# A change to a kernel

A Trainium2 kernel in raw Bass. Each change is traced through the code before it is run; then its result is given, and at the end why.

## The inputs

From the reference program:

~~~python
D_MODEL = 2048
BATCH = 1
SEQ = 256
DEPTH = 2
GRID_W = 64
CTX_LEN = 256
Q_BLOCK = 128
ROPE_THETA = 10000.0
EPS = 1e-6
ALPHA = (2 * DEPTH) ** 0.25
BETA = (8 * DEPTH) ** -0.25
N_EVEN = (DEPTH + 1) // 2
N_ODD = DEPTH // 2
CONV_WIDTH = D_MODEL // 2
CONV_SIZE = 3
MLA_HEADS = D_MODEL // 256
MLA_Q_RANK = 512
MLA_KV_RANK = 512
MLA_NOPE = 128
MLA_ROPE = 64
MLA_V = 128
MIX_EVEN = CONV_WIDTH + MLA_HEADS * MLA_V
EVEN_IN = 3 * CONV_WIDTH + MLA_Q_RANK + MLA_KV_RANK + MLA_ROPE + MIX_EVEN
GQA_HEAD_DIM = 128
GQA_HEADS = D_MODEL // GQA_HEAD_DIM
GQA_KV_HEADS = GQA_HEADS // 4
GQA_GROUP = GQA_HEADS // GQA_KV_HEADS
MIX_ODD = GQA_HEADS * GQA_HEAD_DIM
ODD_IN = MIX_ODD + 2 * GQA_KV_HEADS * GQA_HEAD_DIM + MIX_ODD
DEPTH_2 = 1
W_BRANCH = D_MODEL // 2
N_BRANCH = 3
NA_HEADS = 16
NA_HEAD_DIM = W_BRANCH // NA_HEADS
NA_WIN_H = 8
NA_WIN_W = 16
POOL_WINDOWS = (2, 4, 8, 16)
POOL_GROUPS = len(POOL_WINDOWS)
POOL_GROUP_DIM = W_BRANCH // POOL_GROUPS
RWKV_LORA = 64
def setup_inputs(seed=0):
    out = dict(first_inputs(seed))
    for name, value in second_inputs(seed + 1).items():
        if name != "x":
            out[name + "_2"] = value
    return out
def setup_inputs(seed=0):
    import zlib
    import numpy as np
    out = dict(_drawn_inputs(seed))
    spreads = {}
    factors = {'ctx': 8.0,
     'c_ctx': 4.717,
     'b_mod': 8.0,
     'a_q_norm': 8.0,
     'a_w_qb': 8.0,
     'a_kv_norm': 8.0,
     'a_w_kvb': 4.69,
     'c_w_in': 3.213,
     'c_q_norm': 8.0,
     'c_k_norm': 8.0,
     'c_w_out': 3.177,
     'norm_g_2': 3.87,
     'b_mod_2': 3.977,
     'na_rpb_2': 200.0,
     'pool_scale_2': 14.931,
     'rw_w2_2': 8.0,
     'rw_k_k_2': 128.843,
     'rw_k_a_2': 4.744,
     'rw_lnx_g_2': 64.0,
     'rw_lnx_b_2': 200.0}
    for name, (base, spread) in spreads.items():
        noise = np.random.default_rng([zlib.crc32(name.encode()), seed]).standard_normal(out[name].shape)
        drawn = base * np.exp(spread * noise) if base else spread * noise
        out[name] = jnp.asarray(drawn.astype(out[name].dtype))
    for name, factor in factors.items():
        out[name] = (out[name] * factor).astype(out[name].dtype)
    return out
~~~

## The kernel

This version passes the check below. Parts that the changes do not touch are left out, as marked.

~~~python
import math
from contextlib import ExitStack
import concourse.bass as bass
from concourse import mybir
F32 = mybir.dt.float32
ALU = mybir.AluOpType
ACT = mybir.ActivationFunctionType
AX = mybir.AxisListType.X
ds = bass.ds
P = 128
D = 2048
SEQ = 256
# ... lines 13 to 26 left out
HG = 4
N_LEVELS = 5
# ... lines 29 to 31 left out
    for dst, src in pairs:
# ... lines 33 to 39 left out
class FirstMods:
    def __init__(self, nc, st, name, w, x_sources, vectors):
        self.nc, self.name = nc, name
        self.src = w.rearrange("(p k) n -> p k n", p=P)
# ... lines 44 to 60 left out
        for n, src in enumerate(self.x_sources):
# ... lines 62 to 66 left out
    def run(self, ident, cond_tile, turned, cols, norm_cols, load_next, wait_zeros):
        nc, name = self.nc, self.name
        NX, half = len(self.x), self.n_chunks // 2
        n_groups = NX * KD // 4
        x_of = turned.rearrange("p (k t) -> p k t", k=KD)
        with ExitStack() as st:
# ... lines 73 to 121 left out
            def _(v):
# ... lines 123 to 132 left out
                for g in range(0, n_groups, 2):
                    v.wait_ge(x_turned, g + 1)
                    to, ps = x_group(g)
# ... lines 136 to 151 left out
            def _(act):
                for g in range(1, n_groups, 2):
                    act.wait_ge(x_turned, g + 1)
                    to, ps = x_group(g)
# ... lines 156 to 175 left out
def rotate_heads(nc, name, items, cos_sin, gains=None, buffers=None, wait_source=None):
# ... lines 177 to 179 left out
    def make(st):
# ... lines 181 to 190 left out
        half = st.enter_context(nc.sbuf_tensor(f"{name}_half", [P, hmax], F32))
# ... lines 192 to 264 left out
def rotate_beside(nc, name, items, cos_sin, gains, waits):
    d, hmax = 128, max(i[1] for i in items)
    def make(st, rows_t, affine, gate, wait_copies):
# ... lines 268 to 273 left out
        half = st.enter_context(nc.sbuf_tensor(f"{name}_half", [P, hmax], F32))
# ... lines 275 to 381 left out
def attention(nc, name, ident, loops, heads, q_tiles, parts, q_src, k_src, v_src, dv, out,
# ... lines 383 to 395 left out
    with ExitStack() as st:
# ... lines 397 to 408 left out
        ps = [st.enter_context(nc.psum_tensor(f"{name}_ps{b}", [P, NCH], F32)) for b in range(8)]
# ... lines 410 to 587 left out
    def __init__(self, nc, st, name, cond, chunks, n_buffers, n_pieces, n_acc=2):
        self.cond, self.chunks, self.NB, self.NP, self.KP, self.NA = cond, chunks, n_buffers, n_pieces, KD // n_pieces, n_acc
# ... lines 590 to 631 left out
class ModRows:
    def __init__(self, nc, st, name, ident, jobs, n_cols_jobs, banks, turned_rows, part):
# ... lines 634 to 639 left out
        self.made, self.summed, self.copied, self.rows_loaded, self.added, self.turned, self.taken = [
            nc.alloc_semaphore(f"{name}_{s}") for s in ("made", "summed", "copied", "rows_loaded", "added", "turned", "taken")]
# ... lines 642 to 650 left out
        src = self.jobs[j][0]
# ... lines 652 to 674 left out
    def turn(self, pe):
        pe.wait_ge(self.added, 1)
        pe.wait_ge(self.copied, 4 * (len(self.jobs) - 1))
        for n in range(len(self.turned_rows)):
            pe.transpose(self.banks[2 + n][:, 0:64], self.a[n][:, :], self.ident[:64, :64]).then_inc(self.turned, 1)
# ... lines 680 to 683 left out
    def take(self, v):
# ... lines 685 to 689 left out
        for n, (rows, biases, out, factor) in enumerate(self.turned_rows):
            v.wait_ge(self.turned, n + 1)
            src = self.banks[2 + n][:, 0:64].rearrange("p (c x) -> p c x", c=2)
            to = out.rearrange("p (c x) -> p c x", c=2)
# ... lines 694 to 711 left out
NH, HD = 16, 64
# ... lines 713 to 726 left out
class KeyNorm:
    def __init__(self, nc, st, name):
        self.stat = st.enter_context(nc.sbuf_tensor(f"{name}_stat", [P, 4, NH], F32))
        self.half = st.enter_context(nc.sbuf_tensor(f"{name}_half", [P, NH], F32))
# ... lines 731 to 832 left out
class Store:
    def __init__(self, nc, st, jobs, n_slots):
# ... lines 835 to 845 left out
        self.quarter_read, self.tile_done, self.piece_read, self.piece_made = [
            nc.alloc_semaphore(f"store_{s}") for s in ("quarter_read", "tile_done", "piece_read", "piece_made")]
# ... lines 848 to 907 left out
    def quarter(self, i):
        return self.slot[i % self.NS]
class Outlet:
    def __init__(self, nc, st):
        self.stage = [st.enter_context(nc.sbuf_tensor(f"outlet_stage{n}", [P, NCH], F32)) for n in range(4)]
# ... lines 913 to 927 left out
class Ring:
    def __init__(self, nc, st, name, store, jobs, n_banks, forms=None):
# ... lines 930 to 936 left out
        self.bank = [st.enter_context(nc.psum_tensor(f"{name}_ps{b}", [P, NCH], F32)) for b in range(n_banks)]
# ... lines 938 to 957 left out
        product, n, j = self.claims[m - self.NB]
        if product == "tile":
            wait_tile_taken(self.first[n] + j)
        elif product in (1, 5):
# ... lines 962 to 970 left out
    def units(self, pe, n):
# ... lines 972 to 974 left out
        for q in range(4):
            i = self.store.load_of[self.base + n] + q
            self.store.wait_quarter(pe, i)
            for j, tb in enumerate(tbs):
                out = self.out(self.first[n] + j)
                for k in range(kq):
                    lhs = act_tile(q * kq + k, tb)
                    if len(tbs) == 1:
                        to, first, last = self.thirds(out)[(q * kq + k) % 3], q * kq + k < 3, q * kq + k >= KT - 3
                    else:
                        to, first, last = out, q == 0 and k == 0, q == 3 and k == kq - 1
# ... lines 986 to 1006 left out
        for product in PAIR_ORDER:
# ... lines 1008 to 1027 left out
    def make_form(self, v, n, form):
# ... lines 1029 to 1032 left out
        earlier = [x for x in range(n) if self.pair[x]]
        for piece in range(store.pieces(m)):
# ... lines 1035 to 1037 left out
            made = self.forms(n)[half][:, ks, :width]
            if form == 1:
                store.wait_quarter(v, load + half)
                store.wait_quarter(v, load + 2 + half)
                if earlier:
                    old = self.base + earlier[-1]
                    same = store.pieces(old) == store.pieces(m)
# ... lines 1045 to 1089 left out
        before = sum(len(job[1]) * (job[0].shape[0] // P) for job in self.jobs[:n])
# ... lines 1091 to 1103 left out
class PairInputs:
    STEPS = (5, 6, 3, 7)
    def __init__(self, nc, name, buffer, sum_buffer, KT, T, low, high, sum_low, sum_high):
        self.buffer, self.sum_buffer, self.KT, self.T = buffer, sum_buffer, KT, T
        self.low, self.high, self.sum_low, self.sum_high = low, high, sum_low, sum_high
        self.made = nc.alloc_semaphore(f"{name}_made") if name else None
# ... lines 1110 to 1113 left out
        buffer, half, tbs = {1: (self.buffer, 0, self.low), 2: (self.buffer, 1, self.low), 4: (self.buffer, 1, self.high),
                             5: (self.sum_buffer, 0, self.sum_low), 6: (self.sum_buffer, 1, self.sum_low),
                             7: (self.sum_buffer, 0, self.sum_high), 3: (self.sum_buffer, 1, self.sum_high)}[product]
# ... lines 1117 to 1136 left out
        if self.made is not None and product in self.STEPS:
# ... lines 1138 to 1200 left out
def project(nc, name, store, outlet, act_tile, projections, side, n_banks=8):
    with ExitStack() as st:
# ... lines 1203 to 1205 left out
        thirds = [[st.enter_context(nc.sbuf_tensor(f"{name}_third{n}{r}", [2, NCH], F32)) for r in range(3)]
# ... lines 1207 to 1245 left out
def out_norm_pairs(nc, name, store, outlet, ident, mixed, mixed_buffer, rows_t, turned_in, spare, w_out, x_src, x_dst, gate_rows, gate_bias,
                   gain, bias, scale, shift, projections, side, rms=False):
    with ExitStack() as st:
# ... lines 1249 to 1272 left out
        stat, stage = [sb(f"stat{tb}", [P, 24]) for tb in range(4)], outlet.stage
        n_out = [0 if n < NO else 4 * len(job[1][0]) if is_pair[n] else len(job[1]) for n, job in enumerate(jobs)]
        out_of = [outlet.taken + sum(n_out[:n]) for n in range(len(jobs))]
        before = outlet.take(sum(n_out))
        tp = [st.enter_context(nc.psum_tensor(f"{name}_tp{b}", [P, NCH], F32)) for b in range(4)]
        (pe_done, dve_done, act_done, vec_loaded, gate_made, centred, squared, varied, rooted, turned) = [
            nc.alloc_semaphore(f"{name}_{s}") for s in (
# ... lines 1280 to 1285 left out
        order = []
# ... lines 1287 to 1334 left out
        def after(eng, who, *item):
            eng.wait_ge(sem_of[who], place[who, item])
# ... lines 1337 to 1374 left out
            def turn(what, tb):
                if what == "turn":
                    after(pe, "dve", "rms" if rms else "norm", tb)
                i = uses.index((what, tb))
                if i:
                    after(pe, "dve", *uses[i - 1])
                    after(pe, "act", *uses[i - 1])
                src = turn_source(tb) if what == "turn" else z[tb]
                for b in range(4):
                    for k in range(4 * b, 4 * b + 4):
                        mm = pe.transpose(tp[b][:, (k % 4) * P:(k % 4 + 1) * P], src[:, k * P:(k + 1) * P], ident)
                    mm.then_inc(turned, 1)
# ... lines 1387 to 1399 left out
        def _(v):
# ... lines 1401 to 1415 left out
            def sum_(what, n):
# ... lines 1417 to 1434 left out
                v.scalar_tensor_tensor(zt(tb)[:, cols[c]], zt(tb)[:, cols[c]], ALPHA, y, ALU.mult, ALU.add,
                                       accum_out=stat[tb][:, c:c + 1]).then_inc(dve_done, 1)
# ... lines 1437 to 1450 left out
            def norm(tb):
# ... lines 1452 to 1464 left out
                v.scalar_tensor_tensor(zt(tb)[:, :], zt(tb)[:, :], s[:, 13:14], affine[:, 1, :], ALU.mult,
                                       ALU.add).then_inc(dve_done, 1)
            def rms_(tb):
# ... lines 1468 to 1477 left out
                v.tensor_scalar(turn_source(tb)[:, :], zt(tb)[:, :], s[:, 21:22], None, ALU.mult).then_inc(dve_done, 1)
            def mixed_(tb):
# ... lines 1480 to 1482 left out
                last.then_inc(dve_done, 1)
            def turn(tb):
                for b in (0, 2):
                    v.wait_ge(turned, n_turned("turn", tb) + b + 1)
                    for k in range(4 * b, 4 * b + 4):
                        last = v.tensor_scalar(inner_tile(k, tb), tp[b][:, (k % 4) * P:(k % 4 + 1) * P],
                                               scale(k, tb), shift(k, tb), ALU.mult, ALU.add)
                last.then_inc(dve_done, 1)
# ... lines 1491 to 1517 left out
        def _(act):
# ... lines 1519 to 1523 left out
            def norm(tb):
# ... lines 1525 to 1530 left out
                act.sem_inc(squared, 1)
                act.wait_ge(varied, norms.index(("norm", tb)) + 1)
                act.activation(s[:, 12:13], s[:, 7:8], ACT.Sqrt).then_inc(rooted, 1)
            def rms_(tb):
# ... lines 1535 to 1543 left out
                act.sem_inc(squared, 1)
# ... lines 1545 to 1551 left out
            def turn(tb):
                if turns.index(tb) == 0:
                    act.wait_ge(gate_made, 1)
                for b in (1, 3):
                    act.wait_ge(turned, n_turned("turn", tb) + b + 1)
                    for k in range(4 * b, 4 * b + 4):
                        last = act.activation(inner_tile(k, tb), tp[b][:, (k % 4) * P:(k % 4 + 1) * P], ACT.Identity,
                                              bias=shift(k, tb), scale=scale(k, tb))
                last.then_inc(act_done, 1)
# ... lines 1561 to 1618 left out
def features_and_project(nc, name, store, outlet, ident, proj, I, C, rw, act_tile, projections, mix, pool_w, pool_scale, pooled_to):
    feat, bonus = rw["feat"], rw["bonus"]
    G, GD, HALF = 4, W // 4, W // 2
    with ExitStack() as st:
# ... lines 1623 to 1636 left out
        ps = [st.enter_context(nc.psum_tensor(f"{name}_ps{b}", [P, HALF], F32)) for b in range(4)]
# ... lines 1638 to 1640 left out
        (lora_w_loaded, vec_loaded, sums_loaded, lora_turned, lora_ready, pre_done, pre_biased, gates_ready, sums_done, exps_ready,
         feats_done, pool_loaded, scale_loaded, pooled, diffed, mapped, scaled, pool_stored, copied) = [
            nc.alloc_semaphore(f"{name}_{s}") for s in (
# ... lines 1644 to 1651 left out
        chunks = (slice(0, HD), slice(HD, P))
# ... lines 1653 to 1661 left out
        order, left = [], n_units
# ... lines 1663 to 1693 left out
        def _(pe):
# ... lines 1695 to 1734 left out
            def products():
# ... lines 1736 to 1740 left out
            run = {"lora": lora_, "pre": pre, "sums": sums_, "pool": pool_, "map": map_}
# ... lines 1742 to 1748 left out
        def _(v):
            v.wait_ge(vec_loaded, 16 * len(vecs))
            def add_biases(i):
# ... lines 1752 to 1757 left out
                v.sem_inc(pre_biased, 1)
            def features(i):
# ... lines 1760 to 1799 left out
                v.sem_inc(feats_done, 1)
# ... lines 1801 to 1813 left out
        def _(act):
            def lora_(n):
# ... lines 1816 to 1819 left out
                act.sem_inc(lora_ready, 1)
            def pre(i):
# ... lines 1822 to 1825 left out
                act.sem_inc(gates_ready, 1)
            def sums_(i):
# ... lines 1828 to 1842 left out
                act.sem_inc(exps_ready, 1)
# ... lines 1844 to 1855 left out
            run = {"lora": lora_, "pre": pre, "sums": sums_, "pool": pool_, "copy": copy}
# ... lines 1857 to 1925 left out
def latents_and_project(nc, name, store, outlet, ident, sources, scale, projections, side, sources_of):
    WL, KL = 512, 4
    with ExitStack() as st:
        def sb(n, shape):
            return st.enter_context(nc.sbuf_tensor(f"{name}_{n}", shape, F32))
        turned = sb("turned", [P, 8 * WL])
# ... lines 1932 to 1944 left out
        order, done = [("turn", n) for n in range(4)], 0
# ... lines 1946 to 1956 left out
        def _(pe):
            def turn(n):
                pe.wait_ge(scaled, n + 1)
                if n >= 4:
                    pe.wait_ge(taken, n - 3)
                for k in range(KL):
                    mm = pe.transpose(tp[n % 4][:, k * P:(k + 1) * P], x[n][:, k * P:(k + 1) * P], ident)
                mm.then_inc(filled, 1)
            def products():
# ... lines 1966 to 2027 left out
def attend_and_project(nc, name, store, outlet, ident, plan, scale, dv, act_tile, projections, lead, last_source, first=None,
                       mod_jobs=None, rows_t=None, conv_src=None, inputs=None):
    with ExitStack() as st:
# ... lines 2031 to 2045 left out
        (filled, turn_copied, scored, maxed, exped, p_copied, summed, scaled, zeroed, masked, mask_loaded, copied, gated,
         conv_loaded) = [
            nc.alloc_semaphore(f"{name}_{s}") for s in (
# ... lines 2049 to 2064 left out
        order, left = [], sum(job_units)
# ... lines 2066 to 2162 left out
        made = [item[1:] for item in act_order if item[0] == "result"]
# ... lines 2164 to 2172 left out
        def _(pe):
# ... lines 2174 to 2178 left out
            def turn(item):
                n, i = item[1:]
                if i == 0:
                    pe.wait_ge(loaded[n % plan.slots], load_count(n))
                if rows and (n, i) == (0, 0):
                    rows.wait_banks(pe)
                bank = bank_for(item)
                for j, src in enumerate(turns[n][i].sources):
                    mm = pe.transpose(bank[:turns[n][i].width, j * P:(j + 1) * P], src, ident)
                mm.then_inc(filled, 1)
# ... lines 2189 to 2212 left out
            def products():
# ... lines 2214 to 2238 left out
        def _(v):
# ... lines 2240 to 2246 left out
            v.sem_inc(zeroed, 1)
            def turn(item):
                n, i = item[1:]
                m = use_of[item]
                v.wait_ge(filled, m + 1)
                for dst, at, cols in turns[n][i].targets:
                    last = v.tensor_scalar(dst, tp[m % 2][at, cols], turns[n][i].factor, None, ALU.mult)
                last.then_inc(turn_copied, 1)
# ... lines 2255 to 2297 left out
            def gate_result(key):
                what, n = key
                chunk, tb = place_of(key)
                v.wait_ge(copied, made.index(key) + 1)
# ... lines 2302 to 2342 left out
        def _(act):
# ... lines 2344 to 2376 left out
            def result(what, n):
# ... lines 2378 to 2381 left out
                if not plan.gated:
                    act.wait_ge(copied, made.index((what, n)) + 1)
# ... lines 2384 to 2407 left out
        def _(pool):
# ... lines 2409 to 2415 left out
            def mask(n):
# ... lines 2417 to 2421 left out
                for a in plan.biases(n):
                    last = pool.tensor_tensor(a, a, plan.mask, ALU.add)
# ... lines 2424 to 2551 left out
class Stream:
    def __init__(self, nc, st, name, store, outlet, act_tile, projections):
# ... lines 2554 to 2558 left out
        self.ps = [st.enter_context(nc.psum_tensor(f"{name}_ps{r}", [P, NCH], F32)) for r in range(2)]
# ... lines 2560 to 2601 left out
        act.activation(self.stage(t), self.stage(t), func or ACT.Copy).then_inc(self.evicted, 1)
        act.wait_ge(self.evicted, t + 1)
        self.outlet.store(act, self.out_of + t, dst(tbs[j]))
def rwkv_scan(nc, name, store, outlet, ident, C, rw, act_tile, projections, yo, y_stored):
    feat, scan = rw["feat"], rw["scan"]
    GW = HG * HD
# ... lines 2608 to 2614 stand in the diff
        at, akt, rbt, rkt = [sb(n, [P, HG, HD]) for n in ("at", "akt", "rbt", "rkt")]
        lt = sb("lt", [P, N_LEVELS, HG, HD])
        tm, tmt, y1 = sb("tm", [P, HG, HD]), sb("tmt", [P, HG, HD]), sb("y1", [P, HG, HD])
        tz = sb("tz", [P, HG, P])
        pm, m0, q = sb("pm", [P, HG, HD]), sb("m0", [P, HG, HD]), sb("q", [P, HG, HD])
        dg, m = sb("dg", [P, HG, HD]), sb("m", [P, HG, HD])
        ps = [st.enter_context(nc.psum_tensor(f"{name}_ps{d}", [P, 3, NCH], F32)) for d in range(2)]
        tables = nc.alloc_semaphore(f"{name}_tables")
        raw_loaded = [[nc.alloc_semaphore(f"{name}_raw_loaded{d}{s}") for s in range(2)] for d in range(2)]
        pe_done, dve_done, act_done, pool_done = [
            [nc.alloc_semaphore(f"{name}_{s}{d}") for d in range(2)] for s in ("pe_done", "dve_done", "act_done", "pool_done")]
        gemm_side = Stream(nc, st, f"{name}_g", store, outlet, act_tile, projections)
        block = st.enter_context(nc.Block(no_gpsimd_drain=True))
        groups = NH // HG
        steps = [([2, 3, 0, 1][s], [3, 2, 1, 0][s], s >= 2) for s in range(4)]
        rounds = [(g, s) for g in range(groups) for s in range(4)]
        levels = range(1, N_LEVELS + 1)
        def stages(eng, lat):
# ... lines 2633 to 2641 stand in the diff
        def after(eng, d, who, g, s, stage):
            n = sum(len(stages(who, x[2])) for x in steps[:s]) + stages(who, steps[s][2]).index(stage) + 1
            eng.wait_ge(sem_of[who][d], g * total[who] + n)
        visits = [(g, s, stage, d) for g, s in rounds for stage in stages("pe", steps[s][2]) for d in range(2)]
        visit_of = {v: i for i, v in enumerate(visits)}
        n_units, lead = len(gemm_side.tiles) * KD, 20
        share = {"products": 6, "av": 3, "half": 1}
        room = [0]
        for g, s, stage, d in visits[::2]:
            room.append(room[-1] + share.get(stage.rstrip("12345"), 2))
        def units_by(i):
            return lead + (n_units - lead) * room[i // 2] // room[-1]
        def tiles_by(i):
            return units_by(i) // KD
        def mask(d, i):
            return masks[:, d, i, :].unsqueeze(1).broadcast_to([P, HG, HD])
        def quarter(d, b, o):
            return ps[d][:, b, o * GW:(o + 1) * GW].rearrange("p (h c) -> p h c", c=HD)
        chunks = [slice(0, HD), slice(HD, P)]
        def product(d, o):
            return ps[d][:, 0:2, o * P:(o + 1) * P].rearrange("p e (a c) -> p e a c", c=HD)
        def crossed(d, b, o):
            return ps[d][:, b:b + 2, o * P:(o + 1) * P].rearrange("p e (a c) -> p e a c", c=HD)
        def by_parity(t):
            return t.rearrange("p (a e) c -> p e a c", e=2)
        def mask_by_parity(d, i):
# ... lines 2668 to 2676 stand in the diff
        def _(sp):
            for c in chunks:
                sp.dma_start(masks[c, :, :, :], C["masks"][:, :, c, c].rearrange("d i s t -> s d i t")).then_inc(tables, 16)
                sp.dma_start(eye2[c, :], C["ident"][c, c]).then_inc(tables, 16)
            def load(n, piece):
# ... lines 2682 to 2705 left out
        def _(pe):
            def head(t, h, j):
                b = 64 * (h % 2)
                return t[b:b + 64, 2 * j + h // 2, :]
            def turned(d, g, s, lat):
                loaded(pe, d, g, s)
                if (g, s) != (0, 0):
                    g0, s0 = rounds[4 * g + s - 1]
                    after(pe, d, "dve", g0, s0, "m2")
                    after(pe, d, "act", g0, s0, "y" if steps[s0][2] else "outer")
                for j, f in enumerate((F_A, F_B, F_K, F_R)[:4 if lat else 3]):
                    for p in range(2):
# ... lines 2718 to 2729 stand in the diff
                    for to in range(2):
                        mm = pe.matmul(quarter(d, 2, 0)[chunks[to], h // 2, :], head(ft[d], h, x)[:, chunks[1 - to]],
                                       head(ft[d], h, y)[:, chunks[1 - to]], start=True, stop=True)
                return mm
            by_quadrant = [(h, c, where) for hp in range(0, HG, 2)
                           for h, c, where in ((hp, 0, 0), (hp, 1, 1), (hp + 1, 1, 0), (hp + 1, 0, 1))]
            def products(d, g, s, lat):
# ... lines 2737 to 2743 stand in the diff
                    mm = inner(d, RB, 1, 3)
                mm.then_inc(pe_done[d], 1)
            def av_(d, g, s, lat):
                after(pe, d, "dve", g, s, "ak")
                for h in range(HG):
                    for c in chunks:
                        mm = pe.matmul(quarter(d, 2, 1)[c, h, :], akt[d][c, h, :],
                                       raw[s % 2][d][c, F_V, h * HD:(h + 1) * HD], start=True, stop=True)
                mm.then_inc(pe_done[d], 1)
            def rk(d, g, s, lat):
                after(pe, d, "dve", g, s, "ak")
                inner(d, RK, 2, 3).then_inc(pe_done[d], 1)
# ... lines 2756 to 2765 stand in the diff
                                       tm[d][src, h, :], start=True, stop=True)
                    mm.then_inc(pe_done[d], 1)
# ... lines 2768 to 2799 stand in the diff
                        mm = pe.matmul(turned_tiles(d, 0)[c, h, :], tmt[d][c, h, :], x, start=True, stop=True)
                mm.then_inc(pe_done[d], 1)
            def outer(d, g, s, lat):
                after(pe, d, "act", g, s, "tz")
                x = raw[s % 2][d]
                for h in range(HG):
                    ch = slice(h * HD, (h + 1) * HD)
                    for a in chunks:
                        pe.matmul(quarter(d, 0, 0)[a, h, :], tz[d][a, h, :HD], x[a, F_BH, ch], start=True, stop=True)
# ... lines 2809 to 2820 left out
                def f(d, g, s, lat):
                    after(pe, d, "dve", g, s, "pm" if i == 0 else "m1")
                    c = (d + i) % 2
                    a, b = slice(64 * c, 64 * c + 64), slice(64 * (1 - c), 64 * (1 - c) + 64)
                    for h in range(HG):
                        mm = pe.matmul(turned_tiles(d, 0)[b, h, i * HD:(i + 1) * HD], pm[d][a, h, :], m[d][a, h, :],
                                       start=True, stop=True)
                    mm.then_inc(pe_done[d], 1)
# ... lines 2829 to 2842 left out
            run = {"turned": turned, "products": products, "av": av_, "rk": rk, "tz": tz_, "outer": outer,
                   "chain1": chain(0), "chain2": chain(1), "y": y}
            for k in levels:
                run[f"half{k}"], run[f"level{k}"] = half(k), level(k)
            unit = gemm_side.units(pe)
            for _n in range(units_by(0)):
                next(unit)
            for i, (g, s, stage, d) in enumerate(visits):
                run[stage](d, g, s, steps[s][2])
                for _n in range(units_by(i + 1) - units_by(i)):
                    next(unit)
# ... lines 2854 to 2870 stand in the diff
                v.tensor_tensor(by_parity(akt[d]), product(d, AK), mask_by_parity(d, STRICT), ALU.mult)
                if lat:
                    v.tensor_tensor(by_parity(rbt[d]), product(d, RB), mask_by_parity(d, UPTO), ALU.mult)
                v.drain()
                v.sem_inc(dve_done[d], 1)
            def rk(d, g, s, lat):
# ... lines 2877 to 2891 stand in the diff
                after(v, d, "pool", g, s, "dg")
                v.tensor_tensor(pm[d][:, :, :], quarter(d, 0, 0), dg[d][:, :, :], ALU.add).then_inc(dve_done[d], 1)
            def m_(i):
                def f(d, g, s, lat):
                    after(v, d, "pe", g, s, f"chain{i + 1}")
                    if i == 0:
                        after(v, d, "act", g, s, "outer")
                    c = (d + i) % 2
                    b = slice(64 * (1 - c), 64 * (1 - c) + 64)
# ... lines 2901 to 2911 stand in the diff
                    v.drain()
                    for d in range(2):
# ... lines 2914 to 2921 stand in the diff
                        t += 1
                    run[stage](d, g, s, steps[s][2])
            for rest in range(t, len(gemm_side.tiles)):
                gemm_side.sum_halves(v, rest)
        @block.scalar
        def _(act):
            def copies(name_of_product, pairs):
                def f(d, g, s, lat):
                    after(act, d, "pe", g, s, name_of_product)
                    for dst, src in pairs(d, lat, raw[s % 2][d]):
                        act.activation(dst, src, ACT.Copy)
                    act.drain()
                    act.sem_inc(act_done[d], 1)
                return f
            def y(d, g, s, lat):
                after(act, d, "pe", g, s, "y")
                if g > 0 or s > 2:
                    act.wait_ge(y_stored[d], 48 * (2 * g + s - 2))
                act.activation(by_parity(yo[d]), crossed(d, 1, 2), ACT.Copy).then_inc(act_done[d], 1)
            run = {
                "ft": copies("turned", lambda d, lat, x: [(ft[d][:, 4:8 if lat else 6, :],
                                                        turned_tiles(d, 1)[:, 0:4 if lat else 2, :])]),
                "av": copies("av", lambda d, lat, x: [(x[:, F_AV, :].rearrange("p (h c) -> p h c", h=HG), quarter(d, 2, 1))]),
                "tz": copies("tz", lambda d, lat, x: [(tz[d][:, :, :], turned_tiles(d, 0))]),
# ... lines 2946 to 2958 stand in the diff
            for rest in range(t, len(gemm_side.tiles)):
                gemm_side.evict(act, rest)
        @block.gpsimd
        def _(pool):
            pool.wait_ge(tables, 64)
            eye = eye2[:, :].unsqueeze(1).broadcast_to([P, HG, HD])
            for g, s in rounds:
# ... lines 2966 to 2973 stand in the diff
                        pool.tensor_tensor(lt[d][:, k - 1, :, :], at[d][:, :, :], mask(d, FIRST + k),
                                           ALU.mult).then_inc(pool_done[d], 1)
                for d in range(2):
                    loaded(pool, d, g, s)
                    pool.tensor_tensor(dg[d][:, :, :], raw[s % 2][d][:, F_WC, :].rearrange("p (h c) -> p h c", h=HG),
                                       eye, ALU.mult).then_inc(pool_done[d], 1)
                if lat:
                    for d in range(2):
                        r = (tf, tr)[d] * P
                        after(pool, d, "act", g, s, "y")
                        to = scan[d, r:r + P, g * GW:(g + 1) * GW].rearrange("t (a e c) -> t e a c", e=2, c=HD)
                        src = by_parity(yo[d])
                        pool.dma_start(to[:, 0, :, :], src[:, 0, :, :]).then_inc(y_stored[d], 16)
                        for c in range(2):
                            pool.dma_start(to[chunks[c], 1, :, :], src[chunks[1 - c], 1, :, :]).then_inc(y_stored[d], 16)
def merge_and_out(nc, name, store, outlet, y_stored, ident, h_inputs, h_buffer, mix_src, gate_src, scan_src, bonus_src, logit_src, w_merge, w_branch,
                  w_out, x_src, gate_row, gate_bias, final_gain, lnx_gain, lnx_bias, result):
    with ExitStack() as st:
# ... lines 2992 to 3015 left out
        stage = outlet.stage
# ... lines 3017 to 3021 left out
        stat, half = [sb(f"stat{tb}", [P, 6, NH]) for tb in LAT], sb("half", [P, NH])
# ... lines 3023 to 3036 left out
        order = []
# ... lines 3038 to 3083 left out
        sem_of = {"pe": pe_done, "dve": dve_done, "act": act_done}
        def after(eng, who, *item):
            eng.wait_ge(sem_of[who], place[who, item])
# ... lines 3087 to 3110 left out
            def turn(item):
                what, a, tb, part = item[1:]
                u = transposes.index(item)
                if u >= 4:
                    after(pe, taker[transposes[u - 4]], *transposes[u - 4])
                if what == "b":
                    after(pe, "dve", "mix", a, tb)
                    src = mixes[:, tb, 0, part * NCH:(part + 1) * NCH]
                else:
                    after(pe, "dve", "add", g.first[9 + a] + tb)
                    src = merged[tb][:, cols[a]]
                for k in range(4):
                    mm = pe.transpose(tp[u % 4][:, k * P:(k + 1) * P], src[:, k * P:(k + 1) * P], ident)
                mm.then_inc(pe_done, 1)
# ... lines 3125 to 3137 left out
        def _(v):
            def mix(b, tb):
                v.wait_ge(mix_loaded[tb], 32 * (b + 1) if b < 2 else 64 + 32)
                val, gt = mixes[:, tb, 0, :], mixes[:, tb, 1, :]
                if b < 2:
                    v.tensor_tensor(val, val, gt, ALU.mult).then_inc(dve_done, 1)
# ... lines 3144 to 3162 left out
                v.tensor_scalar(s[:, 2, :], s[:, 0, :], 1.0 / HD, LNX_EPS, ALU.mult, ALU.add).then_inc(varied, 1)
# ... lines 3164 to 3174 left out
                v.tensor_tensor(val, yt, gt, ALU.mult).then_inc(dve_done, 1)
            def turn(item):
                v.wait_ge(pe_done, place["pe", item])
                src = bank_of(item)[:, :].rearrange("p (k t) -> p k t", t=P)
                v.tensor_copy(turned_to(item), src).then_inc(dve_done, 1)
            def add(t):
# ... lines 3181 to 3191 left out
                if b == 0:
                    v.tensor_tensor(m, g.out(t), lg, ALU.mult).then_inc(dve_done, 1)
# ... lines 3194 to 3196 left out
                v.tensor_tensor(m, m, gated[tb][:, :], ALU.add).then_inc(dve_done, 1)
            def gates():
# ... lines 3199 to 3201 left out
                v.sem_inc(dve_done, 1)
# ... lines 3203 to 3217 left out
            def sum_(what, n):
# ... lines 3219 to 3224 left out
                v.tensor_tensor(x[tb][:, cols[c]], x[tb][:, cols[c]], y, ALU.add).then_inc(dve_done, 1)
# ... lines 3226 to 3231 left out
            def final(tb):
# ... lines 3233 to 3240 left out
                v.scalar_tensor_tensor(x[tb], x[tb], s[:, 7:8], gain, ALU.mult, ALU.mult).then_inc(dve_done, 1)
# ... lines 3242 to 3303 left out
        def _(pool):
# ... lines 3305 to 3324 left out
            def load_readout(tb):
                if tb:
                    after(pool, "dve", "mix", 2, 0)
                else:
                    for d in range(2):
                        pool.wait_ge(y_stored[d], 48 * 2 * NH // HG)
# ... lines 3331 to 3358 left out
def build(nc, I, C, result, kind="Internal", upto=99):
# ... lines 3360 to 3385 left out
    with ExitStack() as st:
        ident_t = st.enter_context(nc.sbuf_tensor("ident", [P, P], F32))
        turned = st.enter_context(nc.sbuf_tensor("turned", [P, KD * 4 * P], F32))
        cond = st.enter_context(nc.sbuf_tensor("cond", [P, 2, KD, 2], F32))
        cols = [st.enter_context(nc.sbuf_tensor(f"cols{l}", [P, 96], F32)) for l in range(3)]
        norm_cols = st.enter_context(nc.sbuf_tensor("norm_cols", [P, 24], F32))
        ident = ident_t[:, :]
        def xt(T, base=0):
# ... lines 3394 to 3483 left out
            def f(k, tb):
                a = (tb // 2) * 48 + part * KD + k
                return cols[l][:, a:a + 1]
# ... lines 3487 to 3606 left out
def constants(np):
# ... lines 3608 to 3612 left out
        half = d // 4
# ... lines 3614 to 3631 left out
    i = np.arange(P)
    same = (i[:, None] // W_CHUNK) == (i[None, :] // W_CHUNK)
    before, upto = i[:, None] < i[None, :], i[:, None] <= i[None, :]
    rate = -math.exp(-0.5)
    C["sums"] = np.stack([np.stack([same * m * rate for m in (b, u, ~u, np.ones_like(u))])
                          for b, u in ((before, upto), (before.T, upto.T))]).astype(f)
    masks = []
    for b, u in ((before, upto), (before.T, upto.T)):
        levels = []
# ... lines 3641 to 3647 stand in the diff
def kernel(**inputs):
    import numpy as np
    import concourse.bacc as _bacc
    from concourse.bass_utils import run_bass_kernel_spmd as _run
    nc = _bacc.Bacc("TRN2", target_bir_lowering=False, num_devices=1)
    arrays, I, C = {}, {}, {}
    for name in _INS:
        arrays[f"in_{name}"] = np.ascontiguousarray(inputs[name])
        I[name] = nc.dram_tensor(f"in_{name}", arrays[f"in_{name}"].shape, F32, kind="ExternalInput").ap()
    made = constants(np)
# ... lines 3658 to 3666 left out
    result = nc.dram_tensor("out_0", (1, SEQ, D), F32, kind="ExternalOutput").ap()
# ... lines 3668 to 3670 left out
~~~

## The check

Each version is built for the chip and then run in the instruction-level simulator with its race detector on. The run must end, and the outputs must be finite and agree with the reference within bounds. A version can fail by a data race, a semaphore race, a deadlock, NaN or inf, wrong values, a read of memory that it has not written, or a refusal by the build. The simulator fills memory that was never written with NaN and refuses most reads of bytes that still belong to an earlier tile.

## Change 1, to the kernel above

~~~diff
--- before.py
+++ after.py
@@ -2608,7 +2608,7 @@
     with ExitStack() as st:
         def sb(n, shape):
             return [st.enter_context(nc.sbuf_tensor(f"{name}_{n}{d}", shape, F32)) for d in range(2)]
-        masks = st.enter_context(nc.sbuf_tensor(f"{name}_masks", [P, 2, N_LEVELS + 4, HD], F32))
+        masks = st.enter_context(nc.sbuf_tensor(f"{name}_masks", [P, 2, N_LEVELS + 3, HD], F32))
         eye2 = st.enter_context(nc.sbuf_tensor(f"{name}_eye2", [P, HD], F32))
         raw = [sb(f"raw{s}_", [P, 9, GW]) for s in range(2)]
         ft = sb("ft", [P, 8, P])
@@ -2633,9 +2633,10 @@
             return {
                 "pe": ["turned", "products", "av"] + ["rk"] * lat + [f"{a}{k}" for k in levels for a in ("half", "level")]
                 + ["tz", "outer", "chain1"] + ["y"] * lat + ["chain2"],
-                "dve": ["ft", "at", "ak"] + ["rk"] * lat + [f"{a}{k}" for k in levels for a in ("t", "tt")][:-2] + [f"tt{N_LEVELS}"] + ["pm", "m1", "m2"],
-                "act": ["ft", "av"] + [f"half{k}" for k in levels] + ["tz", "outer"] + ["y"] * lat,
-                "pool": ["eye"] + [f"lt{k}" for k in levels] + ["dg"],
+                "dve": ["ft", "at", "ak", "t0"] + ["rk"] * lat + [f"{a}{k}" for k in levels for a in ("y", "t")][:-1]
+                + ["pm", "m1", "m2"],
+                "act": ["ft", "av"] + [f"tt{k}" for k in levels] + ["tz", "outer"] + ["y"] * lat,
+                "pool": [f"lt{k}" for k in levels] + ["dg"],
             }[eng]
         sem_of = {"pe": pe_done, "dve": dve_done, "act": act_done, "pool": pool_done}
         total = {e: sum(len(stages(e, s[2])) for s in steps) for e in sem_of}
@@ -2668,9 +2669,9 @@
             return masks[:, d, i, :].unsqueeze(1).unsqueeze(1).broadcast_to([P, 2, HG // 2, HD])
         def turned_tiles(d, b):
             return ps[d][:, b, :].rearrange("p (j c) -> p j c", c=P)
-        STRICT, UPTO, FIRST, FIRST_T = 0, 1, 2, N_LEVELS + 3
+        STRICT, UPTO, FIRST = 0, 1, 2
         PACE, N_PIECES = ("products", "level1", "level3", "level5"), 4
-        AT, A_, AK, RB, RK = 0, 1, 2, 3, 2
+        AT, AK, RB, RK = 0, 2, 3, 2
         def loaded(eng, d, g, s):
             eng.wait_ge(raw_loaded[d][s % 2], 16 * N_PIECES * (2 * g + s // 2 + 1))
         @block.sync
@@ -2718,12 +2719,11 @@
                         mm = pe.transpose(turned_tiles(d, j // 2)[:, 2 * (j % 2) + p, :],
                                           raw[s % 2][d][:, f, p * P:(p + 1) * P], ident)
                 mm.then_inc(pe_done[d], 1)
-            def inner(d, o, x, y, cross=False):
+            def inner(d, o, x, y):
                 for hp in range(0, HG, 2):
                     for h, to in ((hp, 0), (hp + 1, 1), (hp, 1), (hp + 1, 0)):
-                        c = 1 - to if cross and h % 2 else to
-                        mm = pe.matmul(product(d, o)[chunks[to], h % 2, h // 2, :], head(ft[d], h, x)[:, chunks[c]],
-                                       head(ft[d], h, y)[:, chunks[c]], start=True, stop=True)
+                        mm = pe.matmul(product(d, o)[chunks[to], h % 2, h // 2, :], head(ft[d], h, x)[:, chunks[to]],
+                                       head(ft[d], h, y)[:, chunks[to]], start=True, stop=True)
                 return mm
             def odd_crossed(d, x, y):
                 for h in range(1, HG, 2):
@@ -2737,7 +2737,6 @@
                 after(pe, d, "dve", g, s, "ft")
                 after(pe, d, "act", g, s, "ft")
                 inner(d, AT, 1, 0)
-                inner(d, A_, 0, 1, cross=True)
                 odd_crossed(d, 1, 0)
                 mm = inner(d, AK, 2, 0)
                 if lat:
@@ -2756,10 +2755,7 @@
             def half(k):
                 def f(d, g, s, lat):
                     after(pe, d, "pool", g, s, f"lt{k}")
-                    if k > 1:
-                        after(pe, d, "dve", g, s, f"t{k - 1}")
-                    elif lat:
-                        after(pe, d, "dve", g, s, "rk")
+                    after(pe, d, "dve", g, s, f"t{k - 1}")
                     for h, c, where in by_quadrant:
                         src = chunks[where]
                         mm = pe.matmul(crossed(d, 0, 1)[chunks[c], h % 2, h // 2, :], lt[d][src, k - 1, h, :],
@@ -2768,32 +2764,16 @@
                 return f
             def level(k):
                 def f(d, g, s, lat):
-                    after(pe, d, "act", g, s, f"half{k}")
+                    after(pe, d, "dve", g, s, f"y{k}")
                     if k > 1:
-                        after(pe, d, "dve", g, s, f"tt{k - 1}")
-                    def update_t(h):
-                        for c in range(2):
-                            to = chunks[1 - c if h % 2 else c]
-                            pe.matmul(crossed(d, 0, 0)[to, h % 2, h // 2, :], tmt[d][chunks[c], h, :],
-                                      y1[d][chunks[c], h, :], start=True, stop=True)
-                    def update_tt(h):
-                        for c in chunks:
-                            mm = pe.matmul(quarter(d, 2, 1)[c, h, :], y1[d][c, h, :], tmt[d][c, h, :],
-                                           start=True, stop=True)
-                        return mm
-                    if k < N_LEVELS:
-                        for h in range(0, HG, 2):
-                            update_t(h)
-                            update_t(h + 1)
-                            update_tt(h)
-                            mm = update_tt(h + 1)
-                    else:
-                        for h in range(HG):
-                            mm = update_tt(h)
+                        after(pe, d, "act", g, s, f"tt{k - 1}")
+                    for h, c, where in by_quadrant:
+                        to = quarter(d, 2, 1)[chunks[c], h, :] if k == N_LEVELS else crossed(d, 0, 0)[chunks[where], h % 2, h // 2, :]
+                        mm = pe.matmul(to, y1[d][chunks[c], h, :], tmt[d][chunks[c], h, :], start=True, stop=True)
                     mm.then_inc(pe_done[d], 1)
                 return f
             def tz_(d, g, s, lat):
-                after(pe, d, "dve", g, s, f"tt{N_LEVELS}")
+                after(pe, d, "act", g, s, f"tt{N_LEVELS}")
                 for h in range(HG):
                     for c in chunks:
                         x = raw[s % 2][d][c, F_A:F_AV + 1:F_AV - F_A, h * HD:(h + 1) * HD]
@@ -2854,17 +2834,26 @@
         @block.vector
         def _(v):
             v.wait_ge(tables, 64)
+            eye = eye2[:, :].unsqueeze(1).broadcast_to([P, HG, HD])
             def ft_(d, g, s, lat):
                 after(v, d, "pe", g, s, "turned")
                 v.tensor_copy(ft[d][:, 0:4, :], turned_tiles(d, 0)).then_inc(dve_done[d], 1)
             def at_(d, g, s, lat):
                 after(v, d, "pe", g, s, "products")
-                a_t, a = product(d, AT), product(d, A_)
+                a_t = product(d, AT)
                 strict = masks[:, d, STRICT, :].unsqueeze(1).broadcast_to([P, HG // 2, HD])
+                v.tensor_tensor(by_parity(tmt[d]), a_t, mask_by_parity(d, FIRST), ALU.mult)
                 v.tensor_tensor(by_parity(at[d])[:, 0, :, :], a_t[:, 0, :, :], strict, ALU.mult)
                 v.tensor_tensor(by_parity(at[d])[:, 1, :, :], quarter(d, 2, 0)[:, 0:HG // 2, :], strict, ALU.mult)
-                v.tensor_tensor(by_parity(tmt[d]), a_t, mask_by_parity(d, FIRST), ALU.mult)
-                v.tensor_tensor(by_parity(tm[d]), a, mask_by_parity(d, FIRST_T), ALU.mult)
+                v.drain()
+                v.sem_inc(dve_done[d], 1)
+            def t0(d, g, s, lat):
+                v.tensor_tensor(tmt[d][:, :, :], tmt[d][:, :, :], eye, ALU.add)
+                v.drain()
+                even, odd = by_parity(tm[d])[:, 0, :, :], by_parity(tm[d])[:, 1, :, :]
+                v.transpose(even, by_parity(tmt[d])[:, 0, :, :])
+                for c in range(2):
+                    v.transpose(odd[chunks[1 - c]], by_parity(tmt[d])[chunks[c], 1, :, :])
                 v.drain()
                 v.sem_inc(dve_done[d], 1)
             def ak(d, g, s, lat):
@@ -2877,15 +2866,15 @@
                 after(v, d, "pe", g, s, "rk")
                 v.tensor_tensor(by_parity(rkt[d]), product(d, RK), mask_by_parity(d, UPTO),
                                 ALU.mult).then_inc(dve_done[d], 1)
+            def y_(k):
+                def f(d, g, s, lat):
+                    after(v, d, "pe", g, s, f"half{k}")
+                    v.tensor_tensor(by_parity(y1[d]), crossed(d, 0, 1), by_parity(eye), ALU.add).then_inc(dve_done[d], 1)
+                return f
             def t_(k):
                 def f(d, g, s, lat):
                     after(v, d, "pe", g, s, f"level{k}")
-                    v.tensor_tensor(by_parity(tm[d]), by_parity(tm[d]), crossed(d, 0, 0), ALU.add).then_inc(dve_done[d], 1)
-                return f
-            def tt_(k):
-                def f(d, g, s, lat):
-                    after(v, d, "pe", g, s, f"level{k}")
-                    v.tensor_tensor(tmt[d][:, :, :], tmt[d][:, :, :], quarter(d, 2, 1), ALU.add).then_inc(dve_done[d], 1)
+                    v.transpose(by_parity(tm[d]), crossed(d, 0, 0)).then_inc(dve_done[d], 1)
                 return f
             def pm_(d, g, s, lat):
                 after(v, d, "pe", g, s, "outer")
@@ -2901,11 +2890,11 @@
                     v.tensor_tensor(m[d][b, :, :], turned_tiles(d, 0)[b, :, i * HD:(i + 1) * HD], m0[d][b, :, :],
                                     ALU.add).then_inc(dve_done[d], 1)
                 return f
-            run = {"ft": ft_, "at": at_, "ak": ak, "rk": rk, "pm": pm_, "m1": m_(0), "m2": m_(1)}
+            run = {"ft": ft_, "at": at_, "ak": ak, "t0": t0, "rk": rk, "pm": pm_, "m1": m_(0), "m2": m_(1)}
             for k in levels:
-                run[f"t{k}"], run[f"tt{k}"] = t_(k), tt_(k)
-            made_by = {"ft": "turned", "at": "products", "ak": "products", "pm": "outer", "m1": "chain1", "m2": "chain2"}
-            made_by.update({f"{a}{k}": f"level{k}" for k in levels for a in ("t", "tt")})
+                run[f"y{k}"], run[f"t{k}"] = y_(k), t_(k)
+            made_by = {"ft": "turned", "at": "products", "ak": "products", "t0": "products", "pm": "outer", "m1": "chain1", "m2": "chain2"}
+            made_by.update({f"{a}{k}": f"{b}{k}" for k in levels for a, b in (("y", "half"), ("t", "level"))})
             t = 0
             for g, s in rounds:
                 if s == 0:
@@ -2914,8 +2903,8 @@
                         v.memset(m[d][:, :, :], 0.0)
                     v.drain()
                 names = stages("dve", steps[s][2])
-                order = [("ft", 0), ("ft", 1), ("at", 0), ("ak", 0), ("at", 1), ("ak", 1)]
-                order += [(stage, d) for stage in names[3:] for d in range(2)]
+                order = [("ft", 0), ("ft", 1), ("at", 0), ("ak", 0), ("at", 1), ("ak", 1), ("t0", 0), ("t0", 1)]
+                order += [(stage, d) for stage in names[4:] for d in range(2)]
                 for stage, d in order:
                     while t < tiles_by(visit_of[(g, s, made_by.get(stage, stage), d)]):
                         gemm_side.sum_halves(v, t)
@@ -2946,13 +2935,18 @@
                 "outer": copies("outer", lambda d, lat, x: [(m0[d][:, :, :], quarter(d, 2, 0))]
                                 + ([(q[d][:, :, :], quarter(d, 1, 1))] if lat else [])),
                 "y": y}
-            for k in levels:
-                run[f"half{k}"] = copies(f"half{k}", lambda d, lat, x: [(by_parity(y1[d]), crossed(d, 0, 1))])
+            def straight(d):
+                even, odd = by_parity(tmt[d])[:, 0, :, :], by_parity(tmt[d])[:, 1, :, :]
+                made = crossed(d, 0, 0)
+                return [(even, made[:, 0, :, :])] + [(odd[chunks[c]], made[chunks[1 - c], 1, :, :]) for c in range(2)]
+            for k in levels[:-1]:
+                run[f"tt{k}"] = copies(f"level{k}", lambda d, lat, x: straight(d))
+            run[f"tt{N_LEVELS}"] = copies(f"level{N_LEVELS}", lambda d, lat, x: [(tmt[d][:, :, :], quarter(d, 2, 1))])
             t = 0
             for g, s in rounds:
                 for stage in stages("act", steps[s][2]):
                     for d in range(2):
-                        while t < tiles_by(max(0, visit_of[(g, s, "turned" if stage == "ft" else stage, d)] - 6)):
+                        while t < tiles_by(max(0, visit_of[(g, s, {"ft": "turned"}.get(stage, stage.replace("tt", "level")), d)] - 6)):
                             gemm_side.evict(act, t)
                             t += 1
                         run[stage](d, g, s, steps[s][2])
@@ -2966,8 +2960,6 @@
                 tf, tr, lat = steps[s]
                 for d in range(2):
                     after(pool, d, "dve", g, s, "at")
-                    pool.tensor_tensor(tm[d][:, :, :], tm[d][:, :, :], eye, ALU.add)
-                    pool.tensor_tensor(tmt[d][:, :, :], tmt[d][:, :, :], eye, ALU.add).then_inc(pool_done[d], 1)
                     pool.tensor_tensor(lt[d][:, 0, :, :], at[d][:, :, :], mask(d, FIRST + 1), ALU.mult).then_inc(pool_done[d], 1)
                 for k in levels[1:]:
                     for d in range(2):
@@ -3641,7 +3633,7 @@
         for k in range(N_LEVELS + 1):
             lo, hi = (i // 2 ** k), (i // 2 ** (k + 1))
             levels.append((hi[:, None] == hi[None, :]) & (lo[:, None] != lo[None, :]) & b)
-        masks.append(np.stack([same & b, same & u] + levels + [levels[0].T]))
+        masks.append(np.stack([same & b, same & u] + levels))
     C["masks"] = np.stack(masks).astype(f)
     C["eye2"] = np.concatenate([np.eye(HD, dtype=f)] * 2)
     return C
~~~

### Trace

1. Hunks in order.
- `masks` shrinks to `N_LEVELS + 3` planes.
- Stage lists: dve gains `t0` and `y{k}`, loses `tt{k}`; act swaps `half{k}` for `tt{k}`; pool loses `eye`.
- `FIRST_T` and `A_` removed.
- `inner` loses `cross`; the `A_` product is removed.
- `half(k)` waits on dve `t{k-1}` for every k; the `rk` wait is removed.
- `level(k)` waits on dve `y{k}` and act `tt{k-1}`; one matmul set, into `crossed(d, 0, 0)` or, at k = 5, `quarter(d, 2, 1)`.
- `tz_` waits on act `tt5`.
- DVE: `eye`, reordered `at_`, new `t0` (add and three transposes), `y_(k)`, and `t_(k)` as a transpose from PSUM.
- `run`, `made_by` and `order` updated.
- ACT: `straight(d)` copies PSUM to `tmt`; `visit_of` key mapped.
- Pool: two `eye` adds removed.
- Constants: the last mask plane removed.

2. Stage counts. The dve list for lat = 1 is ft, at, ak, t0, rk, y1, t1, ..., y4, t4, y5, pm, m1, m2; `[:-1]` drops t5. Every stage increments once, and `order` keeps the per-d list order, so `names[4:]` begins at rk or y1. Pool increments five times for lt and once for dg, matching six names. `"tt3".replace("tt", "level")` gives `level3`; "tz" and "outer" are unchanged. The masks are 2 + 6 = 8 planes, equal to `N_LEVELS + 3`, and the highest index is `FIRST + 5` = 7. All counts agree.

3. PSUM geometry. `ps[d]` is [P, 3, NCH]. `turned_tiles(d, j // 2)[:, 2 * (j % 2) + p, :]` reaches 4 × 128 columns and `product(d, RB)` reaches column 512, so each `ps[d][:, b, :]` is 512 fp32, one 2 KiB bank. `crossed(d, 0, 0)` is columns 0:128 of banks 0 and 1 over all 128 partitions. `crossed(d, 0, 1)` is columns 128:256 of the same banks. `quarter(d, 2, 1)` is bank 2, columns 256:512.

4. Readers after `level(k)`, k = 1 to 4. PE writes `crossed(d, 0, 0)` and increments `pe_done[d]`. Two engines are released by that one value:
- DVE `t_(k)`: `after(v, d, "pe", g, s, f"level{k}")`, then `v.transpose(by_parity(tm[d]), crossed(d, 0, 0))`.
- ACT `tt{k}`: `after(act, d, "pe", g, s, name_of_product)` with `level{k}`, then copies from `made[:, 0, :, :]` and `made[chunks[1 - c], 1, :, :]`, where `made = crossed(d, 0, 0)`.

For g = 0, s = 0, lat = 0, the PE list is turned, products, av, half1, level1, so both wait for `pe_done[0] >= 5`. Does any line order ACT's read against DVE's? `copies` waits only on PE, and `t_` waits only on PE. ACT's previous stage is `av` for d = 1, released by `pe_done[1] >= 3`; DVE's previous stage is `y1` for d = 1. Neither ties one engine to the other's read. The `sum_halves` calls concern the separate `gemm_side` banks and the `evict` calls only `self.stage(t)`, and their waits are left out; they are paced by tile counts. So ScalarE and VectorE read banks 0 and 1, the same quadrants and bytes, with no order between them. The Trainium skill, page "PSUM — Partial Sum Buffer", states that two engines on one bank and quadrant at once raise a collision error, reads against reads included. Before the change each bank had one reader at a time: after `level`, DVE alone read banks 0, 1 and 2, and ACT read banks 0 and 1 only after `half{k}`, which waited on DVE `t{k-1}`. This is a bank conflict in every round and at four levels.

5. PE `half(k+1)` against ACT `tt{k}`. `half(2)` waits on pool `lt2` and dve `t1`, then writes `crossed(d, 0, 1)` in banks 0 and 1. ACT `tt1` reads columns 0:128 of these banks. The wait on act `tt1` comes only in `level(2)`, after `half(2)`. DVE `t1` carries no knowledge of ACT `tt1`, and pool `lt2` follows dve `at`. A TensorE write therefore meets a ScalarE read in one bank and quadrant at disjoint columns, which the same page counts as a collision. DVE `y2`, reading `crossed(d, 0, 1)`, is likewise unordered with `tt1`. This is a second conflict, right behind the first.

6. Removed `rk` wait in `half(1)`. For lat = 1, PE `rk` writes `product(d, RK)`, columns 256:384 of banks 0 and 1, and DVE `rk` reads it. `half(1)` now waits on `t0`, which precedes `rk` in the dve list, so PE writes banks 0 and 1 while DVE `rk` may still read them. This third conflict first occurs at s = 2, later than step 4.

7. `t0`. It reads `tmt[d]` written in `at_`, which ends in `v.drain()`; the add is followed by `v.drain()` before the transposes, and a drain precedes `v.sem_inc`. `tm[d]` is fully written: even heads on all partitions, odd heads through both chunks. The Trainium skill, page "VectorE: DVE Perf Modes", says the DVE transpose works on 32×32 blocks. T after level k is block-diagonal in blocks of 2^(k+1), which is 32 at k = 4, so block transposes suffice for t0 to t4. Whether the builder accepts these 4-D operands or the partition shift, the Trainium skill does not say.

8. `tmt` and `y1` reuse. ACT `tt{k}` overwrites `tmt` after `level{k}` has completed, and `level(k+1)` waits on `tt{k}`. `level(1)` reads the `tmt` of `t0` through its wait on `y1`, later on `dve_done[d]`. `y_(k+1)` overwrites `y1` after `half(k+1)`, which follows `level(k)` in matmul order. `level(5)` writes bank 2 after ACT `av`, since it waits on `tt4`. `at_` of the next round follows `products`, behind `tz`. These accesses are closed by their waits.

9. Values and cycles. With the added identity, y1 = L·T + I in place of L·T, and `y1.T @ tmt` gives the updated transpose directly, so the algebra is consistent. Every wait points to an earlier stage of the chain half, y, level, t or tt, so no cycle forms.

10. Weighing. The ScalarE and VectorE reads after `level1` share banks 0 and 1 with nothing between them, on every schedule, in the first round; the `half2` write against `tt1` follows, and the `rk` conflict comes at s = 2. A refusal of the new transposes would come earlier but no printed line shows one. The forecast is a PSUM bank conflict, reported as a data race.

Verdict before the run: it fails with a data race (chance of passing: 6 in 100).

### Result

The version failed with a data race.

~~~text
PsumBankConflict: PSUM bank conflict (core 0): Activation READ(scan_ps0) and the earlier DVE READ(scan_ps0) both use PSUM bank 0, partitions 0-31, and nothing orders them: the earlier instruction is DVE instruction #2441 and engine Activation is only synchronized with DVE instructions through #2439.
Prior Instruction I-24260 : DVE StreamTranspose wait:S[scan_pe_done0]>=5 out=[dt.float32@scan_tm0_set:[[256, 128], [64, 2], [128, 2], [1, 64]]] in=[dt.float32@scan_ps0_set:[[1536, 128], [512, 2], [1, 128]]]  update:S[scan_dve_done0]++1
Current Instruction I-25785 : ACT Activation wait:S[scan_pe_done0]>=5 out=[dt.float32@scan_tmt0_set:[[256, 128], [128, 2], [1, 64]]] in=[dt.float32@scan_ps0_set:[[1536, 128], [1, 128]], 0, 1, 0] func=ActivationFunctionType.Copy 
~~~

## Trying a fix

Step 4 names this fault: DVE `t1` is the StreamTranspose, instruction #2441, and ACT `tt1` the Activation, both released by `scan_pe_done0` >= 5 and both reading bank 0; ACT knows DVE only through #2439. Steps 5 and 6 name two sibling conflicts, at `half(k+1)` and `rk`, mended as well.

~~~diff
--- before.py
+++ after.py
@@ -2756,5 +2756,7 @@
                 def f(d, g, s, lat):
                     after(pe, d, "pool", g, s, f"lt{k}")
-                    after(pe, d, "dve", g, s, f"t{k - 1}")
+                    after(pe, d, "dve", g, s, "rk" if lat and k == 1 else f"t{k - 1}")
+                    if k > 1:
+                        after(pe, d, "act", g, s, f"tt{k - 1}")
                     for h, c, where in by_quadrant:
                         src = chunks[where]
@@ -2915,7 +2917,9 @@
         @block.scalar
         def _(act):
-            def copies(name_of_product, pairs):
+            def copies(name_of_product, pairs, read_first=None):
                 def f(d, g, s, lat):
                     after(act, d, "pe", g, s, name_of_product)
+                    if read_first:
+                        after(act, d, "dve", g, s, read_first)
                     for dst, src in pairs(d, lat, raw[s % 2][d]):
                         act.activation(dst, src, ACT.Copy)
@@ -2941,5 +2945,5 @@
                 return [(even, made[:, 0, :, :])] + [(odd[chunks[c]], made[chunks[1 - c], 1, :, :]) for c in range(2)]
             for k in levels[:-1]:
-                run[f"tt{k}"] = copies(f"level{k}", lambda d, lat, x: straight(d))
+                run[f"tt{k}"] = copies(f"level{k}", lambda d, lat, x: straight(d), f"t{k}")
             run[f"tt{N_LEVELS}"] = copies(f"level{N_LEVELS}", lambda d, lat, x: [(tmt[d][:, :, :], quarter(d, 2, 1))])
             t = 0
~~~

ACT `tt{k}` now follows DVE `t{k}`, PE `half(k+1)` follows both, and `half(1)` follows DVE `rk` when `lat` holds, so banks 0 and 1 have one user at a time. All waits point backwards in the chain, and `t1` to `t4` exist in the dve list. The risks left are a cycle with the left-out waits of `evict` and `sum_halves`, and values of the new transposes, which the first failure hid. Both look smaller than the chance of a pass. Chance of passing: 83 in 100.

The patched version passed the check.

The pass shows that the check finds no conflict with the three waits in place, and that the new transposes give right values. Of the three, ACT's wait on DVE `t{k}` is the one that orders the reported pair; the patched version was not run on a chip. The patch cures the fault. It gives up the overlap of `t{k}` with `tt{k}`, and of `tt{k}` with `half(k+1)`. The `half` waits were never tested alone, so their need is not proven by a run. DVE `t{k}` could have waited on ACT instead.

## Why change 1 failed

The rule comes from the Trainium skill, page "PSUM — Partial Sum Buffer": two engines may not use one bank and quadrant at once, even for two reads. In the original kernel `copies` served `half{k}`, and `level(k)` waited on act `half{k}` before DVE's `t{k}` read those banks.

On a chip, overlapping reads raise `PSUM_COLLISION` and mostly return wrong data, by that page; both reads are released together, so harm is likely (not run).

The trace in hindsight. Step 4 decided it. One clause there is false: "ACT read banks 0 and 1 only after `half{k}`, which waited on DVE `t{k-1}`". ACT also read bank 1 in `ft`, `outer` and `y`, and bank 0 in `tz`; the `t{k-1}` wait held for k > 1 only. Step 4 set aside `evict` and `sum_halves`, whose waits are left out; the message shows that they do not order the pair. Step 7's doubt is settled for the build and simulator: the patched version passed with the 4-D transposes and `t0`'s partition shift in place. The conflicts of steps 5 and 6 hold in the code but no run reported them; the patched version closes both.

To carry over. When a change lets two engines access PSUM, check that waits, direct or through another engine, put one access after the other, or that the accesses use different banks or quadrants. This holds also when ScalarE and VectorE only read the same matmul result. A shared wait on TensorE does not order two reads.
